# Two-layer modulated transformer: RWKV mixing, gated attention, squared-ReLU MLPs, final RMS norm

A Trainium2 kernel in Tile, and a series of changes to it. Each change is traced through the code, then its result is given.

The kernel runs 1024 tokens of width 1024 in two halves of 512 columns: an RWKV mixing layer with an MLP, then an attention layer with an MLP, and a final RMS norm stored to `ap["out"]`. Many dense products go through `proj` and `mm3`, which use weights and activations split into high and low parts and issue three matmuls per k step into each PSUM bank. Much of the work is written as Python generators that yield between small groups of instructions. `take`, `beside` and `drain` call `next` on them, so that several phases are interleaved in the issued code. Pools give each tag a fixed number of slots, a slot is freed once every access to its tile has finished, and the framework derives the semaphores from the tile accesses.

## The inputs

The reference program's inputs, by name, type and shape:

~~~text
x: float32 [1, 1024, 1024]
c: float32 [1, 1024]
mod_w: float32 [2, 1024, 6144]
mod_b: float32 [2, 6144]
norm_mix_g: float32 [2, 1024]
norm_mlp_g: float32 [2, 1024]
mlp_up: float32 [2, 1024, 4096]
mlp_down: float32 [2, 4096, 1024]
rw_mu: float32 [1, 6, 1024]
rw_wr: float32 [1, 1024, 1024]
rw_wk: float32 [1, 1024, 1024]
rw_wv: float32 [1, 1024, 1024]
rw_wo: float32 [1, 1024, 1024]
rw_w0: float32 [1, 1024]
rw_w1: float32 [1, 1024, 64]
rw_w2: float32 [1, 64, 1024]
rw_a0: float32 [1, 1024]
rw_a1: float32 [1, 1024, 64]
rw_a2: float32 [1, 64, 1024]
rw_g1: float32 [1, 1024, 160]
rw_g2: float32 [1, 160, 1024]
rw_kk: float32 [1, 1024]
rw_ka: float32 [1, 1024]
rw_rk: float32 [1, 16, 64]
rw_lnw: float32 [1, 1024]
rw_lnb: float32 [1, 1024]
rw_v0: float32 [0, 1024]
rw_v1: float32 [0, 1024, 32]
rw_v2: float32 [0, 32, 1024]
kv_norm_g: float32 [1024]
kv_mod_w: float32 [1024, 2048]
kv_mod_b: float32 [2048]
kv_w: float32 [1024, 2064]
kv_fb: float32 [16]
kv_kg: float32 [64]
fx_wqg: float32 [1, 1024, 2048]
fx_qg: float32 [1, 64]
fx_wo: float32 [1, 1024, 1024]
final_g: float32 [1024]
~~~

## The kernel

This version passes the check below. Parts that the changes do not touch are left out, as marked.

~~~python
from contextlib import ExitStack
import concourse.bass as bass
import concourse.tile as tile
from concourse import mybir
F32 = mybir.dt.float32
F32R = mybir.dt.float32r
BF16 = mybir.dt.bfloat16
AF = mybir.ActivationFunctionType
ALU = mybir.AluOpType
AX = mybir.AxisListType
PSUM = bass.MemoryType.PSUM
T = 1024
HT = 512
D = 1024
KT = 8
NH = 16
HD = 64
FF = 4096
NCH = 16
EPS = 1e-6
GN_EPS = 64e-5
DECAY = 0.6065306597126334
_COLS = [("modb0", 48), ("modb1", 48), ("kvmodb", 16), ("nmix0", 8), ("nmix1", 8), ("nmlp0", 8), ("nmlp1", 8),
         ("mu", 48), ("a0", 8), ("kk", 8), ("ka", 8), ("rk", 8), ("lnw", 8), ("lnb", 8),
         ("kvg", 8), ("fing", 8), ("kg", 1), ("qg", 1), ("c", 8), ("fb", 1)]
PC = {}
# ... lines 27 to 30 left out
NPRM = _o
_CC = [("ident", 128), ("ones", 128), ("blk", 128), ("tri", 128), ("mask", 128),
       ("maskqk", 128), ("mask16", 64)]
CC = {}
# ... lines 35 to 38 left out
NCST = _o
# ... lines 40 to 44 left out
    def put(n, a):
        c[:, CC[n]:CC[n] + a.shape[1]] = a
# ... lines 47 to 55 left out
class K:
    def __init__(self, tc, ap, dbg=None):
        self.tc, self.nc, self.ap = tc, tc.nc, ap
        self.dbg = dbg or {}
    def tap(self, name, src):
        if name in self.dbg:
            self.nc.sync.dma_start(out=self.dbg[name], in_=src)
    def col(self, name, i=0, n=1):
        o = PC[name] + i
        return self.prm[:, o:o + n]
    def cst(self, name, w=None):
        o = CC[name]
        return self.cs[:, o:o + (w or dict(_CC)[name])]
    def t(self):
        return self.tp.tile([128, HT], F32, name="t", tag="t")
    def bank(self):
        p, tag, n = self.banks[self.nbank % len(self.banks)]
        self.nbank += 1
        return p.tile([128, HT], F32, name=tag, tag=tag, bufs=n)
    def small(self):
        p, tag, n = self.smalls[self.nsmall % len(self.smalls)]
        self.nsmall += 1
        return p.tile([128, HT], F32, name=tag, tag=tag, bufs=n)
    def load_w(self, src, shape=(128, KT, 128)):
        nc = self.nc
        raw = self.wp.tile(list(shape), F32, name="wraw", tag="wraw", bufs=self.NW[0])
        wh = self.wp.tile(list(shape), F32R, name="wh", tag="wh", bufs=self.NW[1])
        wl = self.wp.tile(list(shape), F32R, name="wl", tag="wl", bufs=self.NW[1])
        self.w_load = nc.sync.dma_start(out=raw, in_=src)
        nc.scalar.copy(out=wh, in_=raw)
        self.weng.tensor_tensor(out=wl, in0=raw, in1=wh.bitcast(F32), op=ALU.subtract)
        return wh, wl
    def mm3(self, ps, wh, wl, hs, k, first, last):
        mm = self.nc.tensor.matmul
        for p, (_, hh, hl) in zip(ps, hs):
            mm(out=p, lhsT=wh, rhs=hh[k], start=first, stop=False)
        for p, (_, hh, hl) in zip(ps, hs):
            mm(out=p, lhsT=wh, rhs=hl[k], start=False, stop=False)
        for p, (_, hh, hl) in zip(ps, hs):
            mm(out=p, lhsT=wl, rhs=hh[k], start=False, stop=last)
    def drain(self, g):
        for _ in g:
            pass
    def beside(self, g, other, n):
        due = 0.0
        while True:
            try:
                next(g)
            except StopIteration as e:
                return e.value
            due += n
            self.take(other, int(due))
            due -= int(due)
    def take(self, g, n):
        for _ in range(n):
            next(g, None)
    def proj(self, hs, src, mts, evac, lead=1):
        mts = list(mts)
        for g in [mts[:lead]] + [[m] for m in mts[lead:]]:
            w = [self.load_w(src(m)) for m in g]
            ps = [[self.bank() for _ in hs] for _ in g]
            for js in ([[j] for j in range(len(hs))] if len(g) > 1 else [range(len(hs))]):
                for k in range(KT):
                    for i in range(len(g)):
                        self.mm3([ps[i][j] for j in js], w[i][0][:, k], w[i][1][:, k], [hs[j] for j in js], k, k == 0, k == KT - 1)
                        yield
            for i, m in enumerate(g):
                for p, h in zip(ps[i], hs):
                    evac(m, h[0], p)
    def split(self, out_h, out_l, src, eng=None):
        self.nc.scalar.copy(out=out_h, in_=src)
        (eng or self.nc.vector).tensor_tensor(out=out_l, in0=src, in1=out_h.bitcast(F32), op=ALU.subtract)
    def mod(self, src, n0, bcol, out):
        nc = self.nc
        mp, bufs, n = self.mod_pool
        for c in range(0, D, n):
            acc = mp.tile([128, n], F32, name="modacc", tag="modacc", bufs=2 if bufs > 5 else 1)
            for k in range(KT):
                w = mp.tile([128, n], F32, name="modw", tag="modw", bufs=bufs)
                self.mod_load = nc.sync.dma_start(out=w, in_=src[k * 128:(k + 1) * 128, n0 + c:n0 + c + n])
                ck = self.cact[:, k:k + 1]
                if k == 0:
                    nc.vector.tensor_scalar(out=acc, in0=w, scalar1=ck, scalar2=None, op0=ALU.mult)
                else:
                    nc.vector.scalar_tensor_tensor(out=acc, in0=w, scalar=ck, in1=acc, op0=ALU.mult, op1=ALU.add)
                yield
            ps = self.small()
            for i in range(n // 128):
                nc.tensor.matmul(out=ps[:, i:i + 1], lhsT=acc[:, i * 128:(i + 1) * 128], rhs=self.cst("ones", 1), start=True, stop=True)
            i = c // 128
            nc.vector.tensor_tensor(out=out[:, i:i + n // 128], in0=ps[:, 0:n // 128], in1=self.prm[:, bcol + i:bcol + i + n // 128], op=ALU.add)
            yield
    def layer_mod(self, l, j):
        o = l * 48 + j * 8
        return self.mod(self.ap["modw"][l], j * D, PC[f"modb{l}"] + j * 8, self.md[:, o:o + 8])
    def mdc(self, l, j):
        return self.md[:, l * 48 + j * 8:l * 48 + j * 8 + 8]
    def gains(self, g, sc, out):
        self.nc.vector.scalar_tensor_tensor(out=out, in0=sc, scalar=1.0, in1=g, op0=ALU.add, op1=ALU.mult)
    def newton(self, ps, eps, out, tmp):
        nc = self.nc
        nc.vector.scalar_tensor_tensor(out=tmp, in0=out, scalar=-0.5, in1=out, op0=ALU.mult, op1=ALU.mult)
        nc.vector.scalar_tensor_tensor(out=tmp, in0=ps, scalar=eps, in1=tmp, op0=ALU.add, op1=ALU.mult)
        nc.vector.scalar_tensor_tensor(out=out, in0=tmp, scalar=1.5, in1=out, op0=ALU.add, op1=ALU.mult)
    def rms(self, x, out, groups=(3, 7)):
        self.drain(self.rms_g(x, out, groups))
    def rms_g(self, x, out, groups=(3, 7)):
        nc = self.nc
        ps = self.small()
        for k in range(KT):
            sq = self.t()
            nc.scalar.activation(out=sq, in_=x[k], func=AF.Square)
            if k == 0 or k - 1 in groups:
                acc = sq
            else:
                nc.gpsimd.tensor_tensor(out=acc, in0=acc, in1=sq, op=ALU.add)
            if k in groups:
                nc.tensor.matmul(out=ps, lhsT=self.ones_d, rhs=acc, start=k == groups[0], stop=k == KT - 1)
                yield
        nc.scalar.activation(out=out, in_=ps, func=AF.Ln, bias=self.eps)
        nc.scalar.activation(out=out, in_=out, func=AF.Exp, scale=-0.5)
        self.newton(ps, self.eps, out, self.t())
    def normed(self, x, rs, A, sh, hh, hl):
        nc = self.nc
        for k in range(KT):
            t = self.t()
            nc.vector.scalar_tensor_tensor(out=t, in0=x[k], scalar=A[:, k:k + 1], in1=rs, op0=ALU.mult, op1=ALU.mult)
            nc.scalar.activation(out=hh[k], in_=t, func=AF.Identity, bias=sh[:, k:k + 1])
            nc.vector.scalar_tensor_tensor(out=hl[k], in0=t, scalar=sh[:, k:k + 1], in1=hh[k].bitcast(F32), op0=ALU.add, op1=ALU.subtract)
    def pool(self, es, name, bufs=1, side="left", space=None):
        kw = dict(space=space) if space else {}
        return es.enter_context(self.tc.tile_pool(name=name, bufs=bufs, side=side, **kw))
    def run(self, stop=99):
        tc, nc, ap = self.tc, self.nc, self.ap
        V, S = nc.vector, nc.scalar
        with ExitStack() as es:
            cp = self.cp = self.pool(es, "const")
            self.prm = cp.tile([128, NPRM], F32, name="prm")
            nc.sync.dma_start(out=self.prm, in_=ap["prm"])
            self.cs = cp.tile([128, NCST], F32, name="cs")
            nc.sync.dma_start(out=self.cs, in_=ap["cst"])
            self.eps = cp.tile([128, 1], F32, name="eps")
            V.memset(self.eps, EPS)
            self.gneps = cp.tile([128, 1], F32, name="gneps")
            V.memset(self.gneps, GN_EPS)
            self.ones_d = cp.tile([128, 128], F32, name="ones_d")
            V.memset(self.ones_d, 1.0 / D)
            self.blk_m = cp.tile([128, 128], F32, name="blk_m")
            V.tensor_scalar(out=self.blk_m, in0=self.cst("blk"), scalar1=1.0 / HD, scalar2=None, op0=ALU.mult)
            self.identb = cp.tile([128, 128], BF16, name="identb")
            V.tensor_copy(out=self.identb, in_=self.cst("ident"))
            self.maskqk = cp.tile([128, 128], BF16, name="maskqk")
            V.tensor_copy(out=self.maskqk, in_=self.cst("maskqk"))
            self.cact = cp.tile([128, 8], F32, name="cact")
# ... lines 210 to 212 left out
            self.a0h = cp.tile([128, 8], F32, name="a0h")
            V.tensor_scalar(out=self.a0h, in0=self.col("a0", 0, 8), scalar1=0.5, scalar2=None, op0=ALU.mult)
            self.kah = cp.tile([128, 8], F32, name="kah")
            V.tensor_scalar(out=self.kah, in0=self.col("ka", 0, 8), scalar1=0.5, scalar2=None, op0=ALU.mult)
            self.ka1 = cp.tile([128, 8], F32, name="ka1")
            V.tensor_scalar(out=self.ka1, in0=self.col("ka", 0, 8), scalar1=-0.5, scalar2=1.0, op0=ALU.mult, op1=ALU.add)
            self.qg8 = cp.tile([128, 1], F32, name="qg8")
            V.tensor_scalar(out=self.qg8, in0=self.col("qg"), scalar1=-HD ** -0.5, scalar2=None, op0=ALU.mult)
            self.md = cp.tile([128, 112], F32, name="md")
            self.A = cp.tile([128, 40], F32, name="A")
            self.G = cp.tile([128, 32], F32, name="G")
            dr = es.enter_context(tc.tile_pool(name="dram", bufs=1, space=bass.MemoryType.DRAM))
            dt = lambda n, s, d=F32: dr.tile(s, d, name=n)
# ... lines 226 to 244 left out
            self.zt = zp.tile([128, T], F32, name="zt")
            self.sv = zp.tile([128, KT, HD], F32, name="sv")
# ... lines 247 to 254 left out
            wo = lambda m: ap["wo"][m]
            def beside():
                yield from dense
                el.close()
                self.xq = self.pool(e1, "x0", side="right")
                self.hp = self.pool(ed, "hp", 8, side="right")
                self.mid = self.pool(eg, "mid", 3, side="right")
                while self.ngated < KT:
                    yield
                x[0] = self.load_x(self.xq, 0)
                hs = self.gated(0, self.hp)
                yield from self.proj([hs], wo, range(KT), self.residual(x, self.G[:, 0:8]), lead=2)
                yield from self.mlp(x, 0, (0,), self.hp, self.mid)
            m0 = beside()
            units(m0)
            xq, hp, md = self.xq, self.hp, self.mid
            er.close()
            if stop <= 2:
                return
            ex = es.enter_context(ExitStack())
            px = self.pool(ex, "px", space=PSUM)
            self.banks = [(pg, "pj", 2)] * 2 + [(px, "pk", 4)] * 4
            self.smalls = [(pg, "pms", 1), (px, "pmt", 1)]
            x[1] = self.load_x(self.pool(es, "x1"), 1)
            e3 = es.enter_context(ExitStack())
            hp2 = self.pool(e3, "hp2", 8)
            eh = es.enter_context(ExitStack())
            hp1 = self.pool(eh, "hp1", 8)
            with ExitStack() as e2:
                self.mod_pool = self.pool(e2, "mp"), 2, D
                hs = self.gated(1, hp1)
                self.take(m0, self.ND[0])
                self.drain(self.proj([hs], wo, range(KT), self.residual(x, self.G[:, 0:8]), lead=2))
                m1 = self.mlp(x, 0, (1,), hp1, md)
                self.take(m1, 2)
                self.take(m0, self.ND[1])
                self.drain(m0)
                self.take(m1, 40)
                def mods():
                    for j in range(6):
                        yield from self.layer_mod(1, j)
                    for j in range(2):
                        yield from self.mod(ap["kvmodw"], j * D, PC["kvmodb"] + j * 8, self.md[:, 96 + j * 8:104 + j * 8])
                self.beside(mods(), m1, self.NMD)
                for o, j in ((16, 2), (24, 5)):
                    V.tensor_scalar(out=self.G[:, o:o + 8], in0=self.mdc(1, j), scalar1=1.0, scalar2=None, op0=ALU.add)
                self.gains(self.col("nmix1", 0, 8), self.mdc(1, 1), self.A[:, 16:24])
                self.gains(self.col("nmlp1", 0, 8), self.mdc(1, 4), self.A[:, 24:32])
                self.gains(self.col("kvg", 0, 8), self.md[:, 104:112], self.A[:, 32:40])
                self.take(m1, 100)
                rs = self.rs = [xq.tile([128, HT], F32, name=f"rs{j}") for j in range(2)]
                self.rms(x[0], rs[0])
                kv = self.norm_half(x, 0, rs[0], self.A[:, 32:40], self.md[:, 96:104], hp)
                q0 = self.norm_half(x, 0, rs[0], self.A[:, 16:24], self.mdc(1, 0), hp2)
                self.drain(m1)
            eg.close()
            for n in self.dbg:
# ... lines 312 to 316 left out
            def queries():
                yield from self.query(q0, ev)
                q1 = self.norm_half(x, 1, rs[1], self.A[:, 16:24], self.mdc(1, 0), hp)
                yield from self.query(q1, ev)
            q = queries()
            self.phase_kv(x, rs, kv, hp1, q, ev)
            eh.close()
            ex.close()
# ... lines 325 to 327 left out
            e3.close()
            self.phase_out(x, hp, pg, es)
    def norm_half(self, x, j, rs, A, sh, hp):
        hh = [hp.tile([128, HT], F32R, name="hh", tag="hh") for k in range(KT)]
        hl = [hp.tile([128, HT], F32R, name="hl", tag="hl") for k in range(KT)]
        self.normed(x[j], rs, A, sh, hh, hl)
        return j, hh, hl
    N0 = 17
    NR = 4
    NMD = 4.5
    SG = 2
    EF = 1
    NG8 = 0.8
    UA = 7
    UC = 10
    NMW = 5
    NMA = 7
    KL = 4
    RP = 0
    MK = 0
    KA = 16
    NS0 = 40
    NS = 1.5
    NA = 2.2
    NW = (2, 2)
    NB = 5.4
    NC = 3
    NP = (3, 3, 3)
    PR = 2.2
    NG = 2
    ND = (20, 40)
    GATE = True
    def tap_x(self, x, stop, at):
        if stop == at:
            for j in range(2):
                for k in range(KT):
                    self.nc.sync.dma_start(out=self.ap["out"][k][:, j * HT:(j + 1) * HT], in_=x[j][k])
        return stop == at
    def load_x(self, pool, j):
        x = [pool.tile([128, HT], F32, name=f"x{j}{k}") for k in range(KT)]
        for k in range(KT):
            self.nc.sync.dma_start(out=x[k], in_=self.ap["xT"][k][:, j * HT:(j + 1) * HT])
        return x
    def phase_rwkv(self, es):
        tc, nc, ap = self.tc, self.nc, self.ap
        V, S, G = nc.vector, nc.scalar, nc.gpsimd
# ... lines 374 to 376 left out
        al = hp1.tile([64, T], F32, name="al")
        def lw(ns, k):
            t = hp1.tile([128, 160], F32, name="lw", tag="lw", bufs=3)
            o = 0
            for n in ns:
                w = ap[n].shape[2]
                nc.sync.dma_start(out=t[:, o:o + w], in_=ap[n][:, k])
                o += w
            return t
        h = [None, [hp1.tile([128, HT + 1], F32, name=f"hb{k}") for k in range(KT)]]
        eh = ExitStack()
        hp0 = self.pool(eh, "h0", side="right")
        h[0] = [hp0.tile([128, HT + 1], F32, name=f"ha{k}") for k in range(KT)]
# ... lines 390 to 394 left out
        with ExitStack() as ex:
            xp = self.pool(ex, "xin")
            x = [self.load_x(xp, 0), None]
            rs = [xp.tile([128, HT], F32, name=f"rs{j}") for j in range(2)]
            def norm_g(j):
                for k in range(KT):
                    if j == 0:
                        G.memset(h[0][k][:, 0:1], 0.0)
                    else:
                        G.tensor_copy(out=h[1][k][:, 0:1], in_=h[0][k][:, HT:HT + 1])
                    t = self.t()
                    V.scalar_tensor_tensor(out=t, in0=x[j][k], scalar=self.A[:, k:k + 1], in1=rs[j], op0=ALU.mult, op1=ALU.mult)
                    S.activation(out=h[j][k][:, 1:], in_=t, func=AF.Identity, bias=self.mdc(0, 0)[:, k:k + 1])
                    yield
            with ExitStack() as e2:
                self.mod_pool = self.pool(e2, "mp", side="right"), self.NMA, D
                self.rms(x[0], rs[0], range(KT))
                self.drain(self.layer_mod(0, 1))
                self.gains(self.col("nmix0", 0, 8), self.mdc(0, 1), self.A[:, 0:8])
                self.drain(self.layer_mod(0, 0))
            ex.enter_context(tc.issue_after(self.mod_load.ins))
            self.drain(norm_g(0))
            self.mod_pool = self.pool(eh, "mp2", side="right"), self.NMW, D
            def second():
                x[1] = self.load_x(xp, 1)
                yield from self.rms_g(x[1], rs[1])
                yield from norm_g(1)
            k = self.stream(h, 0, 2, xj, ev, al, self.KL)
            self.take(k, self.KA)
            k = self.both(self.lora_wa(h, 0, lw, al), k, 1)
            self.take(k, self.NS0)
            def mods():
                for i in (2, 3, 4, 5):
                    yield from self.layer_mod(0, i)
                V.tensor_scalar(out=self.G[:, 0:8], in0=self.mdc(0, 2), scalar1=1.0, scalar2=None, op0=ALU.add)
                V.tensor_scalar(out=self.G[:, 8:16], in0=self.mdc(0, 5), scalar1=1.0, scalar2=None, op0=ALU.add)
                self.gains(self.col("nmlp0", 0, 8), self.mdc(0, 4), self.A[:, 8:16])
            m = mods()
            if self.MK:
                with tc.issue_after(self.w_load.ins):
                    self.take(m, 2)
            self.beside(second(), k, self.NS)
            for _ in k:
                self.take(m, self.MK)
        r = self.stream(h, 0, 1, xj, ev, al)
        if self.RP:
            with tc.high_priority():
                self.take(r, 1)
            self.take(r, 16)
        else:
            self.take(r, 17)
        v = self.stream(h, 0, 0, xj, ev, al)
        def done():
            self.banks, self.smalls = banks, smalls
            self.take(v, self.N0)
            eh.close()
        def dense():
            yield from v
            yield from self.lora_wa(h, 1, lw, al)
            for i in (1, 2, 0):
                yield from self.stream(h, 1, i, xj, ev, al)
            yield from self.lora_g(h, 1, lw)
        def rest():
            for _ in self.both(self.lora_g(h, 0, lw), r, 3):
                self.take(m, 1)
                yield
            self.drain(m)
        return rest(), done, dense()
    def both(self, a, b, n):
        for _ in a:
            yield
            for _ in range(n):
                if next(b, 0) is None:
                    yield
        yield from b
    def lora_wa(self, h, j, lw, al):
        nc, S = self.nc, self.nc.scalar
        s = slice(j * HT, (j + 1) * HT)
        ps = self.bank()
        for k in range(KT):
            w = lw(("w1", "a1"), k)
            xx = self.shift(h[j][k])
            for i, o in ((1, 0), (4, 64)):
                nc.tensor.matmul(out=ps[o:o + 64], lhsT=w[:, o:o + 64], rhs=self.mix(h[j][k], xx, i, k), start=k == 0, stop=k == KT - 1)
                yield
        S.activation(out=self.zt[0:64, s], in_=ps[0:64], func=AF.Tanh)
        S.copy(out=al[:, s], in_=ps[64:128])
    def lora_g(self, h, j, lw):
        nc, S = self.nc, self.nc.scalar
        s = slice(j * HT, (j + 1) * HT)
        ps = [self.bank() for _ in range(2)]
        for k in range(KT):
            w = lw(("g1",), k)
            xg = self.mix(h[j][k], self.shift(h[j][k]), 5, k)
            for p, o, n in ((ps[0], 0, 128), (ps[1][96:128], 128, 32)):
                nc.tensor.matmul(out=p, lhsT=w[:, o:o + n], rhs=xg, start=k == 0, stop=k == KT - 1)
                yield
        g = self.t()
        for a, p in ((g, ps[0]), (self.zt[96:128, s], ps[1][96:128])):
            S.activation(out=a, in_=p, func=AF.Tanh, scale=0.5)
            nc.gpsimd.tensor_scalar(out=a, in0=a, scalar1=0.5, scalar2=0.5, op0=ALU.mult, op1=ALU.add)
        nc.sync.dma_start(out=self.gad[:, s], in_=g)
    def stream(self, h, half, which, xj, ev, al, lead=2):
        nc, ap = self.nc, self.ap
        V, S, PE = nc.vector, nc.scalar, nc.tensor
# ... lines 500 to 502 left out
        def e(n, b=2):
            return ev.tile([128, HT], F32, name=n, tag=n, bufs=b)
        def evac_v(m, j, ps):
# ... lines 506 to 512 left out
            mean = ev.tile([128, 8], F32, name="vm", tag="vm")
# ... lines 514 to 520 left out
        def evac_r(m, j, ps):
            v = e("e0")
            S.copy(out=v, in_=ps)
            nc.sync.dma_start(out=self.Rd[m][:, s], in_=v)
        st = []
        def evac_k(m, j, ps):
# ... lines 527 to 539 left out
            for m, kr, kk in st:
                a2, at, kp = ev.tile([64, 128], F32, name="a2", tag="a2"), e("e2", 1), e("e3", 1)
# ... lines 542 to 554 left out
        for k in range(KT):
            x = self.mix(h[j][k], self.shift(h[j][k]), mu, k)
            a = xj.tile([128, HT], F32R, name="xh", tag="xh")
            b = xj.tile([128, HT], F32R, name="xl", tag="xl")
# ... lines 559 to 562 left out
    def shift(self, h):
        xx = self.t()
        self.nc.gpsimd.tensor_tensor(out=xx, in0=h[:, 0:HT], in1=h[:, 1:HT + 1], op=ALU.subtract)
        return xx
    def mix(self, h, xx, j, k):
        o = self.t()
        self.nc.vector.scalar_tensor_tensor(out=o, in0=xx, scalar=self.col("mu", j * 8 + k), in1=h[:, 1:HT + 1], op0=ALU.mult, op1=ALU.add)
        return o
    def phase_wkv(self, es, rest, done):
        tc, nc, ap = self.tc, self.nc, self.ap
        V, S, G, PE = nc.vector, nc.scalar, nc.gpsimd, nc.tensor
        ident = self.cst("ident")
        H = (slice(0, 64), slice(64, 128))
        C = 8
        W = C * HD
        def where(u):
            j, g, q = u // 8, u % 8 // 2, u % 2
            return j, 2 * g, slice(j * HT + q * 256, j * HT + (q + 1) * 256)
# ... lines 581 to 583 left out
        def lng(n, shape, bufs=2):
            return pool["s"].tile(shape, F32, name=n, tag=n, bufs=bufs)
        def erl(n, shape, bufs=2):
            return wa.tile(shape, F32, name=n, tag=n, bufs=bufs)
        def bank(n, bufs=1):
            return (self.pe if n == "pe" else pool["p"]).tile([128, 512], F32, name=n, tag=n, bufs=bufs)
        P = erl("P", [128, C, HD + 1], 1)
# ... lines 591 to 596 left out
        def each(lhs, rhs, rows=64, r0=0, o0=0, n=64, ps=None):
            ps = ps if ps is not None else bank("pl", 2)
            for c in range(C):
                for e in range(2):
                    b, o = e * 64 + r0, e * 64 + o0
                    PE.matmul(out=ps[o:o + rows, c * n:(c + 1) * n], lhsT=lhs(b, c), rhs=rhs(b, c), start=True, stop=True)
                if c == 3 and n == 64:
                    yield
            yield
            return ps[:, 0:C * n].rearrange("p (c t) -> p c t", t=n)
# ... lines 607 to 732 left out
            def small(n, bufs=2):
                return lng(n, [128, 2, HD], bufs)
            def scaled(st, c):
                sp = small("sp")
                G.tensor_tensor(out=sp, in0=st, in1=pc[:, :, c:c + 1].broadcast_to([128, 2, HD]), op=ALU.mult)
                return sp
            def state():
                return bank("pq")[:, 0:128].rearrange("p (q d) -> p q d", q=2)
            def both(ps, lhs, rhs, start, stop):
                for e in range(2):
                    ins = PE.matmul(out=ps[H[e]], lhsT=lhs[H[e]], rhs=rhs[H[e]], start=start, stop=stop)
                return ins
# ... lines 745 to 785 left out
        def gate(u, w):
            j, p, ts = where(u)
            y, bv, rs = w["y"], self.t(), self.t()
            ga = lng("ga", [128, 256], 1)
            nc.sync.dma_start(out=ga, in_=self.gad[:, ts])
            nc.sync.dma_start(out=two(bv), in_=pair(self.bvd, p, ts))
            S.activation(out=rs, in_=y, func=AF.Square)
            ps = self.small()
            PE.matmul(out=ps, lhsT=self.blk_m, rhs=rs, start=True, stop=True)
            yield
            S.activation(out=rs, in_=ps, func=AF.Ln, bias=self.gneps)
            S.activation(out=rs, in_=rs, func=AF.Exp, scale=-0.5)
            ps = self.small()
            for q in range(2):
# ... lines 800 to 802 left out
                nc.sync.dma_start(out=g2[96:128, 1], in_=ap["g2"][p + q][128:160])
                V.scalar_tensor_tensor(out=y[:, c], in0=y[:, c], scalar=self.col("lnw", p + q), in1=rs[:, c], op0=ALU.mult, op1=ALU.mult)
                V.scalar_tensor_tensor(out=y[:, c], in0=y[:, c], scalar=self.col("lnb", p + q), in1=bv[:, c], op0=ALU.add, op1=ALU.add)
                PE.matmul(out=ps[:, c], lhsT=g2[:, 0], rhs=ga, start=True, stop=False)
# ... lines 807 to 812 left out
        def step(gens):
            for _ in range(self.NR):
                for g in gens:
                    g[2] += g[1] / self.NR
                    while g[2] >= 1:
                        g[2] -= 1
                        next(g[0], None)
        def units(beside):
            for u in range(2):
                self.beside(early(u, ws[u]), rest, self.NP[u])
            self.drain(rest)
            done()
            pool.update(s=self.pool(es, "wkv", 2), p=self.pool(es, "pm", space=PSUM))
            pool["d"] = [(pool["s"].tile([128, C, HD], F32, name=f"dn{i}", bufs=1), pool["s"].tile([128, C, HD], F32, name=f"dT{i}", bufs=1)) for i in range(2)]
            for pr in pool["d"]:
                for d in pr:
                    G.memset(d, 0.0)
            self.beside(late(0, ws[0]), beside, self.NP[2])
            last = iter(())
            for u in range(2 * KT):
                def prep():
                    if self.EF and u + 2 < 2 * KT:
                        yield from early(u + 2, ws[u + 2])
                    if u + 1 < 2 * KT:
                        yield from late(u + 1, ws[u + 1])
                    if not self.EF and u + 2 < 2 * KT:
                        yield from early(u + 2, ws[u + 2])
                pg = prep()
                gens = [[pg, self.PR, 0.0], [last, self.NG8 if u == 8 else self.NG, 0.0], [beside, self.NA if u < self.UA else self.NC if u < self.UC else self.NB, 0.0]]
                ch = chain(u, ws[u])
                while True:
# ... lines 844 to 847 left out
                    with ExitStack() as ea:
# ... lines 849 to 851 left out
                        step(gens)
                self.drain(pg)
                self.drain(last)
                last = gate(u, ws[u])
            self.drain(last)
        return units
    def gated(self, j, hp):
        hh, hl = [], []
        for k in range(KT):
            t = self.t()
            self.nc.sync.dma_start(out=t, in_=self.yd[k][:, j * HT:(j + 1) * HT])
            hh.append(hp.tile([128, HT], F32R, name="hh", tag="hh"))
            hl.append(hp.tile([128, HT], F32R, name="hl", tag="hl"))
            self.split(hh[k], hl[k], t)
        return j, hh, hl
    def residual(self, x, gain):
        def evac(m, j, ps):
            self.nc.vector.scalar_tensor_tensor(out=x[j][m], in0=ps, scalar=gain[:, m:m + 1], in1=x[j][m], op0=ALU.mult, op1=ALU.add)
        return evac
    def out_fox(self, x, j, hp):
        hh, hl = [], []
        for k in range(KT):
            t = self.t()
            self.nc.sync.dma_start(out=t, in_=self.od[k][:, j * HT:(j + 1) * HT])
            hh.append(hp.tile([128, HT], F32R, name="hh", tag="hh"))
            hl.append(hp.tile([128, HT], F32R, name="hl", tag="hl"))
            self.split(hh[k], hl[k], t)
        yield from self.proj([(j, hh, hl)], lambda m: self.ap["fwo"][m], range(KT), self.residual(x, self.G[:, 16:24]))
    def mlp(self, x, l, js, hp, md):
        nc, ap = self.nc, self.ap
        hs = []
        for j in js:
            rs = md.tile([128, HT], F32, name="mr", tag="mr", bufs=2)
            yield from self.rms_g(x[j], rs)
            hs.append(self.norm_half(x, j, rs, self.A[:, 8 + 16 * l:16 + 16 * l], self.mdc(l, 3), hp))
        gain = self.G[:, 8 + 16 * l:16 + 16 * l]
        mid = {}
        def up(c):
            def evac(m, j, ps):
                h = mid[m, j] = md.tile([128, HT], F32R, name="mh", tag="mh"), md.tile([128, HT], F32R, name="ml", tag="ml")
                r = md.tile([128, HT], F32, name="mr", tag="mr", bufs=2)
                nc.scalar.activation(out=r, in_=ps, func=AF.Relu)
                nc.vector.tensor_tensor(out=r, in0=ps, in1=r, op=ALU.mult)
                self.split(*h, r)
            yield from self.proj(hs, lambda m: ap["up"][l][m], range(c * 2, c * 2 + 2), evac, lead=2 if c == 0 else 1)
        def down(c):
            ms = [[(j, [mid[c * 2 + k, j][0] for k in range(2)], [mid[c * 2 + k, j][1] for k in range(2)]) for j in js]][0]
            evac = self.residual(x, gain)
            for q in range(2):
                wh, wl = self.load_w(ap["down"][l][c * 2 + q], (128, 2, 4, 128))
                for i in range(4):
                    ps = [self.bank() for _ in js]
                    for k in range(2):
                        self.mm3(ps, wh[:, k, i], wl[:, k, i], ms, k, k == 0, k == 1)
                        yield
                    for j, p in zip(js, ps):
                        evac(q * 4 + i, j, p)
# ... lines 909 to 913 left out
    def evac_norm(self, ev, dst, gain, n):
        nc = self.nc
        V, S, PE = nc.vector, nc.scalar, nc.tensor
        st = []
        def f(m, j, ps):
            sq = ev.tile([128, HT], F32, name="sq", tag="sq", bufs=3)
# ... lines 920 to 922 left out
            st.append((m, j, ps, pn, ev.tile([128, HT], F32, name="rn", tag="rn", bufs=3), sq))
# ... lines 924 to 929 left out
            for m, j, ps, pn, rn, sq in st:
                self.newton(pn, self.eps, rn, sq)
                V.scalar_tensor_tensor(out=sq, in0=ps, scalar=gain, in1=rn, op0=ALU.mult, op1=ALU.mult)
                o = [ev.tile([128, HT], F32R, name=t, tag=t) for t in ("qh", "ql")]
# ... lines 934 to 938 left out
    def query(self, hs, ev):
        nc = self.nc
        norm = self.evac_norm(ev, self.Qd, self.qg8, 1)
        def evac(m, j, ps):
            if m < KT:
                return norm(m, j, ps)
            o = ev.tile([128, HT], F32, name="sq", tag="sq", bufs=3)
            nc.scalar.activation(out=o, in_=ps, func=AF.Tanh, scale=0.5)
            nc.vector.tensor_scalar(out=o, in0=o, scalar1=0.5, scalar2=0.5, op0=ALU.mult, op1=ALU.add)
            nc.sync.dma_start(out=self.Gd[m - KT][:, j * HT:(j + 1) * HT], in_=o)
        yield from self.proj([hs], lambda m: self.ap["wqg"][m], [m for i in range(KT) for m in (i, KT + i)], evac)
    def phase_kv(self, x, rs, kv, hp1, q, ev):
        tc, nc, ap = self.tc, self.nc, self.ap
        V, S, PE = nc.vector, nc.scalar, nc.tensor
        ident = self.cst("ident")
        with ExitStack() as es:
            fp = self.pool(es, "fgate", 1)
            self.rms(x[1], rs[1])
            self.take(q, self.NK)
            def er(n, b=2):
                return ev.tile([128, HT], F32R, name=n, tag=n, bufs=b)
            norm = self.evac_norm(ev, self.K2d, self.col("kg"), 2)
            def evac(m, j, ps):
# ... lines 962 to 964 left out
                v = ev.tile([128, HT], F32, name="sq", tag="sq", bufs=3)
# ... lines 966 to 970 left out
                for e2, n in ((0, "qh"), (1, "ql")):
# ... lines 972 to 974 left out
                    nc.sync.dma_start(out=self.V2d[m * 2 + e2][:, j * 4:(j + 1) * 4], in_=o.rearrange("p a i d -> p a (i d)").bitcast(F32))
            hs = [kv, self.norm_half(x, 1, rs[1], self.A[:, 32:40], self.md[:, 96:104], hp1)]
            mts = [m for i in range(KT) for m in (i, KT + i)]
            g = self.proj(hs, lambda m: (ap["wk2"][m] if m < KT else ap["wv2"][m - KT]), mts, evac, lead=self.LK)
            self.take(g, 16 * self.LK + 8)
            wf, wfl = self.load_w(ap["wf"], (128, KT, NH))
            ps = [self.bank() for _ in range(2)]
            for k in range(KT):
                self.mm3([p[0:NH] for p in ps], wf[:, k], wfl[:, k], hs, k, k == 0, k == KT - 1)
            fx = fp.tile([NH, T], F32, name="fx", bufs=1)
            fa = fp.tile([NH, T], F32, name="fa", bufs=1)
# ... lines 986 to 990 left out
            V.scalar_tensor_tensor(out=fx, in0=fx, scalar=0.0, in1=fa, op0=ALU.min, op1=ALU.subtract)
            self.take(g, 16)
            pt = self.small()
            for i in range(8):
                PE.transpose(out=pt[:, i * NH:(i + 1) * NH], in_=fx[:, i * 128:(i + 1) * 128], identity=ident[0:NH, 0:NH])
            lf = fp.tile([128, 8, NH], F32, name="lf", tag="lf", bufs=1)
            V.tensor_copy(out=lf, in_=pt[:, 0:128].rearrange("p (a h) -> p a h", h=NH))
            lf2 = lf.rearrange("p a h -> p (a h)")
            self.take(g, 8)
            pc = self.small()
            PE.matmul(out=pc[:, 0:128], lhsT=self.cst("tri"), rhs=lf2, start=True, stop=True)
            PE.matmul(out=pc[:, 128:256], lhsT=self.cst("ones"), rhs=lf2, start=True, stop=True)
            tot = fp.tile([128, 9, NH], F32, name="tot", tag="tot", bufs=1)
# ... lines 1004 to 1007 left out
            F = fp.tile([128, 128], F32, name="F", bufs=1)
            V.tensor_tensor(out=F, in0=pc[:, 0:128], in1=tot[:, 0:8].rearrange("p a h -> p (a h)"), op=ALU.add)
            nf = fp.tile([128, 2, 128], F32, name="nf", tag="nf", bufs=1)
            nr = fp.tile([128, 128], F32R, name="nr", tag="nr", bufs=1)
# ... lines 1012 to 1014 left out
            for i in range(2):
                for j in range(2):
                    self.take(g, 8)
                    fr = er("qh")
                    pt = self.small()
# ... lines 1020 to 1023 left out
                    nc.sync.dma_start(out=self.Fd[:, i, j * HT:(j + 1) * HT], in_=fr[0:NH].bitcast(F32))
            self.drain(g)
    def phase_fox(self, q, pg):
        with ExitStack() as ea:
            wp = self.pool(ea, "att0", 2)
            psa = self.pool(ea, "psa", 1, space=PSUM)
            self.banks = [(pg, "pj", 2)]
            self.smalls = [(pg, "pms", 1)]
            self.take(q, self.NF0)
            self.beside(self.attend(0, wp, psa), q, self.NQ)
            self.drain(q)
    def phase_out(self, x, hp, pg, es):
        with ExitStack() as em:
            md = self.pool(em, "mid1", 3, side="right")
            def first():
                yield from self.out_fox(x, 0, hp)
                yield from self.mlp(x, 1, (0,), hp, md)
            m0 = first()
            with ExitStack() as ea:
                wp = self.pool(ea, "att1", 2)
                psa = self.pool(ea, "psa1", 1, space=PSUM)
                self.beside(self.attend(1, wp, psa), m0, self.NM)
            px = self.pool(es, "px2", space=PSUM)
            self.banks = [(pg, "pj", 2)] * 2 + [(px, "pk", 4)] * 4
            self.smalls = [(pg, "pms", 1), (px, "pmt", 1)]
            hp1 = self.pool(es, "hp1", 8)
            md1 = self.pool(es, "mid2", 6)
            self.take(m0, self.NF)
            self.drain(self.out_fox(x, 1, hp1))
            m1 = self.mlp(x, 1, (1,), hp1, md1)
            self.take(m1, 2)
            self.drain(m0)
        self.take(m1, 100)
        fin = self.pool(es, "fin", 8)
        self.beside(self.phase_final(x, 0, fin), m1, 4)
        self.drain(m1)
        self.drain(self.phase_final(x, 1, fin))
    LK = 3
    NK = 32
    NF0 = 16
    NQ = 1.6
    NM = 2.4
    NF = 36
    def attend(self, half, wp, psa):
        tc, nc = self.tc, self.nc
        V, S, G, PE = nc.vector, nc.scalar, nc.gpsimd, nc.tensor
# ... lines 1070 to 1073 left out
        def load(h):
            p, e = divmod(h, 2)
            rows = slice(e * 64, (e + 1) * 64)
            kh = wp.tile([128, nk], F32R, name="kh", tag="kh")
            qs = wp.tile([128, HT], F32R, name="qs", tag="qs")
            ka = wp.tile([66, nk], F32R, name="ka", tag="ka")
            qa = wp.tile([66, HT], F32R, name="qa", tag="qa")
            va = wp.tile([128, nk // 128, 128], F32R, name="va", tag="va")
# ... lines 1082 to 1090 left out
        def scores(ops, t, l, Ps):
# ... lines 1092 to 1099 left out
            m = wp.tile([128, 2], F32, name="m", tag="m", bufs=4)
            for i in range(ns):
                o = psa.tile([128, 512], F32, name="ps", tag="ps", bufs=2)
# ... lines 1103 to 1110 left out
            P = wp.tile([128, (half * 4 + 2 * j + 2) * 128], F32, name=f"P{b}", tag=f"P{b}")
# ... lines 1112 to 1118 left out
        po2 = psa.tile([128, 512], F32, name="po")
        def values(ops, j, Ps, o, e, then):
# ... lines 1121 to 1136 left out
            for k in range(0, n, 2):
                pt = psa.tile([128, 512], F32, name="pt", tag="pt", bufs=2)
# ... lines 1139 to 1141 left out
                th = wp.tile([128, 512], F32R, name="th", tag="th", bufs=2 + half)
                tl = wp.tile([128, 512], F32R, name="tl", tag="tl", bufs=2 + half)
# ... lines 1144 to 1148 left out
        def finish(h, l, o):
# ... lines 1150 to 1152 left out
            r1 = wp.tile([128, 4], F32, name="r1", tag="r1")
# ... lines 1154 to 1156 left out
            r = wp.tile([4, 128], F32, name="r", tag="r")
# ... lines 1158 to 1161 left out
            rb = wp.tile([128, HT], F32, name="rb", tag="rb", bufs=1)
            g = wp.tile([128, HT], F32, name="g", tag="g", bufs=1)
# ... lines 1164 to 1171 left out
        for h in range(NH):
            e = h % 2
            nxt = load(h + 1) if h + 1 < NH else None
            if e == 0:
                o = wp.tile([128, HT], F32, name="og", tag="og")
            l = wp.tile([128, 2, 4], F32, name="l", tag="l")
# ... lines 1178 to 1186 left out
        yield from prev
        pend.pop()()
    def phase_final(self, x, j, pool):
        nc = self.nc
        rs = self.rs[j]
        n = 3
        y = [pool.tile([128, HT], F32, name="yf", tag="yf") for k in range(n)]
        for k in range(n):
            nc.scalar.activation(out=y[k], in_=x[j][k], func=AF.Copy, scale=self.col("fing", k))
        yield from self.rms_g(x[j], rs, (3, 6, 7))
        for k in [i for p in zip(range(n), range(n, 2 * n)) for i in p] + list(range(2 * n, KT)):
            yield
            if k < n:
                t = y[k]
                nc.gpsimd.tensor_tensor(out=t, in0=t, in1=rs, op=ALU.mult)
            else:
                t = pool.tile([128, HT], F32, name="yf", tag="yf")
                nc.vector.scalar_tensor_tensor(out=t, in0=x[j][k], scalar=self.col("fing", k), in1=rs, op0=ALU.mult, op1=ALU.mult)
            nc.sync.dma_start(out=self.ap["out"][k][:, j * HT:(j + 1) * HT], in_=t)
def layout(inputs):
    import numpy as np
    g = {k: np.asarray(v) for k, v in inputs.items()}
    c = np.ascontiguousarray
    def colp(v):
        return v.reshape(-1, 128).T
    def packw(w):
        k, m = w.shape
        return c(w.reshape(k // 128, 128, m // 128, 128).transpose(2, 1, 0, 3))
    prm = np.zeros((128, NPRM), np.float32)
    def put(n, a):
        prm[:a.shape[0], PC[n]:PC[n] + a.shape[1]] = a
    for l in range(2):
        put(f"modb{l}", colp(g["mod_b"][l]))
        put(f"nmix{l}", colp(g["norm_mix_g"][l]))
        put(f"nmlp{l}", colp(g["norm_mlp_g"][l]))
    put("kvmodb", colp(g["kv_mod_b"]))
    put("mu", colp(g["rw_mu"][0].reshape(-1)))
    for n, s in (("a0", "rw_a0"), ("kk", "rw_kk"), ("ka", "rw_ka"), ("rk", "rw_rk"), ("lnw", "rw_lnw"), ("lnb", "rw_lnb")):
# ... lines 1225 to 1227 left out
    put("kg", np.tile(g["kv_kg"], 2)[:, None])
    put("qg", np.tile(g["fx_qg"][0], 2)[:, None])
# ... lines 1230 to 1233 left out
    return {
# ... lines 1235 to 1237 left out
        "modw": c(g["mod_w"]),
        "kvmodw": c(g["kv_mod_w"]),
        "w1": kp(g["rw_w1"][0]), "a1": kp(g["rw_a1"][0]), "g1": kp(g["rw_g1"][0]),
        "w2": split8(np.concatenate([g["rw_w2"][0], g["rw_w0"]], 0)),
# ... lines 1242 to 1248 left out
def kernel(**inputs):
# ... lines 1250 to 1254 left out
    for n, a in layout(inputs).items():
        arrays[f"in_{n}_dram"] = a
        ap[n] = nc.dram_tensor(f"in_{n}_dram", a.shape, mybir.dt.from_np(a.dtype), kind="ExternalInput").ap()
    ap["out"] = nc.dram_tensor("out_0_dram", [KT, 128, T], F32, kind="ExternalOutput").ap()
# ... lines 1259 to 1263 left out
TCKW = dict(schedule_with_timeline_sim=True)
~~~

## The check

Each version is built for the chip and then run in the instruction-level simulator with its race detector on. The run must end, and the outputs must be finite and agree with the reference within bounds. A version can fail by a data race (a PSUM bank conflict among them), a semaphore race, a deadlock, NaN or inf, wrong values, a read of memory that it has not written, or a refusal by the build. The simulator fills memory that was never written with NaN and refuses most reads of bytes that still belong to an earlier tile. Tile gives a tile its slot at its first write; tiles of one tag take their slots in the order in which the code first writes them, while other ready work may be reordered; a deadlock over slots is found when the kernel is built.

## Change 1, to the kernel above

~~~diff
--- before.py
+++ after.py
@@ -891,7 +891,7 @@
                 h = mid[m, j] = md.tile([128, HT], F32R, name="mh", tag="mh"), md.tile([128, HT], F32R, name="ml", tag="ml")
                 r = md.tile([128, HT], F32, name="mr", tag="mr", bufs=2)
                 nc.scalar.activation(out=r, in_=ps, func=AF.Relu)
-                nc.vector.tensor_tensor(out=r, in0=ps, in1=r, op=ALU.mult)
+                nc.vector.tensor_tensor(out=r, in0=r, in1=r, op=ALU.mult)
                 self.split(*h, r)
             yield from self.proj(hs, lambda m: ap["up"][l][m], range(c * 2, c * 2 + 2), evac, lead=2 if c == 0 else 1)
         def down(c):
~~~

In `up`'s `evac`, the multiply that squares the activated value now reads `r` for both inputs instead of `ps` and `r`. Two things are to be checked: whether `r` times `r` equals `ps` times `r` for every sign of `ps`, and whether the bank behind `ps` stays held until the `Relu` activation, now its only reader, has read it.

`r` is written by `nc.scalar.activation(out=r, in_=ps, func=AF.Relu)`, so it equals `ps` where `ps` is positive and is 0 elsewhere. On a positive element both products are the square of `ps`. On a negative element the earlier product is `ps` times 0 and the new one is 0 times 0, which differ only in the sign of zero. The square of the ReLU is kept for every sign.

Both inputs are now one SBUF tile. The page "VectorE: DVE Perf Modes" of the Trainium skill ties its hang to two SBUF inputs that start in different quadrants, and one tile has one start.

The bank comes from `self.bank()` in `proj`. Eight k steps of three matmuls, 24 in all, write it, and the activation reads it. A slot is released after all accessors of its tile, so the next tile given that slot waits for the activation. The multiply depends on `r`, which the activation writes, so it runs on finished data and no longer needs the bank.

Verdict: it passes the check.

Result: the version passed the check.

## Change 2, to the kernel above

~~~diff
--- before.py
+++ after.py
@@ -334,7 +334,7 @@
         return j, hh, hl
     N0 = 17
     NR = 4
-    NMD = 4.5
+    NMD = 1
     SG = 2
     EF = 1
     NG8 = 0.8
~~~

The constant `NMD`, which sets how many steps of `m1` follow each step of `mods()`, goes from 4.5 to 1. Two things are to be checked: whether the steps of `m1` left over are all issued before `eg.close()` releases `md`, and whether `self.rms` and the two `norm_half` calls find free slots in the shared tags while `m1` is partway through.

Each modulation yields nine times, eight in its k loop and one after the add, because `n` is `D` and the loop over `c` has one trip. Eight modulations give 72 yields, so `beside` now takes 72 steps of `m1` where it took 324. `self.take(m1, 100)` follows, and `self.drain(m1)` calls `next` until the generator ends. That drain is the last line inside the `e2` block and `eg.close()` comes after it, so every user of the `md` tiles is issued while the pool is open.

`self.rms` takes `small()` and `t()` tiles. `m1` used these in its own `rms_g` and `norm_half`, which the 42 steps of `self.take(m1, 2)` and `self.take(m1, 40)` have passed. From there it takes weights, `pj` and `pk` banks, and `mh`, `ml`, `mr`.

The `norm_half` calls take eight `hh` and eight `hl` from `hp`, whose earlier readers belong to the drained `m0`, and from the fresh `hp2`. No slot waits on an unissued step of `m1`.

Verdict: it passes the check.

Result: the version passed the check.

## Change 3, on top of change 1

~~~diff
--- before.py
+++ after.py
@@ -290,12 +290,12 @@
                 self.take(m0, self.ND[1])
                 self.drain(m0)
                 self.take(m1, 40)
-                def mods():
-                    for j in range(6):
-                        yield from self.layer_mod(1, j)
-                    for j in range(2):
-                        yield from self.mod(ap["kvmodw"], j * D, PC["kvmodb"] + j * 8, self.md[:, 96 + j * 8:104 + j * 8])
-                self.beside(mods(), m1, self.NMD)
+                for j in range(6):
+                    self.drain(self.layer_mod(1, j))
+                    self.take(m1, 40)
+                for j in range(2):
+                    self.drain(self.mod(ap["kvmodw"], j * D, PC["kvmodb"] + j * 8, self.md[:, 96 + j * 8:104 + j * 8]))
+                    self.take(m1, 40)
                 for o, j in ((16, 2), (24, 5)):
                     V.tensor_scalar(out=self.G[:, o:o + 8], in0=self.mdc(1, j), scalar1=1.0, scalar2=None, op0=ALU.add)
                 self.gains(self.col("nmix1", 0, 8), self.mdc(1, 1), self.A[:, 16:24])
@@ -334,7 +334,7 @@
         return j, hh, hl
     N0 = 17
     NR = 4
-    NMD = 4.5
+    NMD = 1
     SG = 2
     EF = 1
     NG8 = 0.8
@@ -456,7 +456,7 @@
             yield from self.lora_g(h, 1, lw)
         def rest():
             for _ in self.both(self.lora_g(h, 0, lw), r, 3):
-                self.take(m, 1)
+                self.take(m, self.NMD)
                 yield
             self.drain(m)
         return rest(), done, dense()
@@ -1055,9 +1055,9 @@
             self.drain(m0)
         self.take(m1, 100)
         fin = self.pool(es, "fin", 8)
-        self.beside(self.phase_final(x, 0, fin), m1, 4)
+        self.phase_final(x, 0, fin)
         self.drain(m1)
-        self.drain(self.phase_final(x, 1, fin))
+        self.phase_final(x, 1, fin)
     LK = 3
     NK = 32
     NF0 = 16
@@ -1193,9 +1193,8 @@
         y = [pool.tile([128, HT], F32, name="yf", tag="yf") for k in range(n)]
         for k in range(n):
             nc.scalar.activation(out=y[k], in_=x[j][k], func=AF.Copy, scale=self.col("fing", k))
-        yield from self.rms_g(x[j], rs, (3, 6, 7))
+        self.rms(x[j], rs, (3, 6, 7))
         for k in [i for p in zip(range(n), range(n, 2 * n)) for i in p] + list(range(2 * n, KT)):
-            yield
             if k < n:
                 t = y[k]
                 nc.gpsimd.tensor_tensor(out=t, in0=t, in1=rs, op=ALU.mult)
~~~

The modulations run one after another with 40 steps of `m1` after each, `NMD` becomes 1 and now paces `rest`, and `phase_final` loses its yields and is called directly. Two things are to be checked: whether a bare call of `phase_final` issues every store to `ap["out"]`, and whether draining each modulation whole leaves `modw`, `modacc` and `small()` slots that can be freed.

The diff turns `yield from self.rms_g(x[j], rs, (3, 6, 7))` into `self.rms(...)`, which drains that generator, and deletes the `yield` in the loop. No other `yield` stands in `phase_final`, so a call now executes its body. The loop visits 0, 3, 1, 4, 2, 5, 6, 7 and issues eight stores; two calls issue 16 and fill both halves. A call makes three plus five `yf` tiles, the eight slots of `fin`, and the stores that free them for the second call are issued in the first. `self.drain(m0)` precedes the first call and `self.drain(m1)` the second, so both `x` halves are final.

A modulation has two `modw` slots, one `modacc` slot and one `small()` bank. Each `modw` is freed by its one vector read, `modacc` by eight matmuls, and the bank by the add into `self.md`, all issued before `drain` returns.

The paused `m1` is past its own norm and holds none of these tags. In `rest`, `self.NMD` is 1, the step count it had.

Verdict: it passes the check.

Result: the version passed the check.

## Change 4, on top of change 1

~~~diff
--- before.py
+++ after.py
@@ -275,7 +275,8 @@
             px = self.pool(ex, "px", space=PSUM)
             self.banks = [(pg, "pj", 2)] * 2 + [(px, "pk", 4)] * 4
             self.smalls = [(pg, "pms", 1), (px, "pmt", 1)]
-            x[1] = self.load_x(self.pool(es, "x1"), 1)
+            xq1 = self.pool(es, "x1")
+            x[1] = self.load_x(xq1, 1)
             e3 = es.enter_context(ExitStack())
             hp2 = self.pool(e3, "hp2", 8)
             eh = es.enter_context(ExitStack())
@@ -334,7 +335,7 @@
         return j, hh, hl
     N0 = 17
     NR = 4
-    NMD = 4.5
+    NMD = 1
     SG = 2
     EF = 1
     NG8 = 0.8
@@ -456,7 +457,7 @@
             yield from self.lora_g(h, 1, lw)
         def rest():
             for _ in self.both(self.lora_g(h, 0, lw), r, 3):
-                self.take(m, 1)
+                self.take(m, self.NMD)
                 yield
             self.drain(m)
         return rest(), done, dense()
@@ -1055,9 +1056,9 @@
             self.drain(m0)
         self.take(m1, 100)
         fin = self.pool(es, "fin", 8)
-        self.beside(self.phase_final(x, 0, fin), m1, 4)
+        self.phase_final(x, 0, fin)
         self.drain(m1)
-        self.drain(self.phase_final(x, 1, fin))
+        self.phase_final(x, 1, fin)
     LK = 3
     NK = 32
     NF0 = 16
@@ -1193,9 +1194,8 @@
         y = [pool.tile([128, HT], F32, name="yf", tag="yf") for k in range(n)]
         for k in range(n):
             nc.scalar.activation(out=y[k], in_=x[j][k], func=AF.Copy, scale=self.col("fing", k))
-        yield from self.rms_g(x[j], rs, (3, 6, 7))
+        self.rms(x[j], rs, (3, 6, 7))
         for k in [i for p in zip(range(n), range(n, 2 * n)) for i in p] + list(range(2 * n, KT)):
-            yield
             if k < n:
                 t = y[k]
                 nc.gpsimd.tensor_tensor(out=t, in0=t, in1=rs, op=ALU.mult)
~~~

The `x1` pool gets the name `xq1`, `NMD` becomes 1 and also paces `rest`, and `phase_final` loses its yields and is called directly. Two things are to be checked: whether `phase_final` without any yield issues all its instructions at the bare call, and whether fewer `m1` steps beside `mods()` still leave every tile of `m1` a slot in the order written.

`phase_final` loses the `yield` in its loop, and its `yield from self.rms_g` becomes a call of `self.rms`. With no `yield` left it is an ordinary function, so each bare call runs three `AF.Copy` activations, the three matmuls of groups 3, 6 and 7, and eight stores on `nc.sync`. For half 0, `self.drain(m0)` stands earlier; for half 1, `self.drain(m1)` stands between the calls. All 16 stores are issued over finished `x` tiles.

`mods()` yields 72 times, so 72 steps of the `m1` in `run` are taken beside it, then 100, and `self.drain(m1)` issues the rest. Between those lines the other code takes `modw`, `modacc`, `small()` banks, `t`, and `hh` and `hl` of `hp` and `hp2`. Only `m1` takes weights, `pj` and `pk` banks and `mh`, `ml`, `mr` there, so the order within each of those tags is that of `m1` alone.

`xq1` is a new name and does not rebind `xq`, from which `rs` is taken; its pool stays on `es`. `self.take(m, self.NMD)` still takes one step.

Verdict: it passes the check.

Result: the version passed the check.

## Change 5, to the kernel above

~~~diff
--- before.py
+++ after.py
@@ -1055,9 +1055,9 @@
             self.drain(m0)
         self.take(m1, 100)
         fin = self.pool(es, "fin", 8)
-        self.beside(self.phase_final(x, 0, fin), m1, 4)
+        self.phase_final(x, 0, fin)
         self.drain(m1)
-        self.drain(self.phase_final(x, 1, fin))
+        self.phase_final(x, 1, fin)
     LK = 3
     NK = 32
     NF0 = 16
~~~

The two uses of `phase_final` at the end of `phase_out` become bare calls, without `beside` or `drain` around them. Two things are to be checked: whether a bare call of `phase_final`, as it is defined here, issues the stores that fill `ap["out"]`, and whether `self.drain(m1)` issues every update of `x[1]` ahead of the final norm that reads it.

`phase_final` as defined here contains `yield from self.rms_g(x[j], rs, (3, 6, 7))` and a `yield` at the head of its loop, so it is a generator function. Calling it only builds a generator object; its first statement runs when something calls `next`. `beside` and `drain` were what did so. The two bare calls discard their objects, so none of the `AF.Copy` activations, the norm matmuls or the eight `nc.sync.dma_start` stores per half is issued. The only other printed store to `ap["out"]` is in `tap_x`, behind `if stop == at`.

`self.drain(m1)` still runs the MLP generator to its end, so every `residual` update of `x[1]` is issued. That order is sound, but the norm that should read the tiles never exists.

Nothing waits on the missing stores, so the build accepts the code and the run ends. The output tensor is never written and holds the simulator's NaN fill in every element.

Verdict: it produces NaN or inf.

Result: the version produced NaN or inf.

~~~text
output 0 (1, 1024, 1024): relative error nan (under 2e-2 is asked for); farthest at (0, 0, 0): nan for 37.111358642578125; 1048576 of 1048576 elements are not finite
~~~
